# A change to a kernel

A Trainium2 kernel in Tile. Each change is traced through the code before it is run; then its result is given, and at the end why.

## The inputs

From the reference program:

~~~python
D_MODEL = 1024
BATCH = 1
SEQ = 256
DEPTH = 2
D_MIX = D_MODEL
HEAD_DIM = 64
RET_HEADS = 4
RET_WIDTH = RET_HEADS * HEAD_DIM
RET_CHUNK = 128
ROPE_BASE = 10000.0
NSA_HEADS = 8
NSA_KV_HEADS = 2
NSA_GROUP = NSA_HEADS // NSA_KV_HEADS
NSA_WIDTH = NSA_HEADS * HEAD_DIM
NSA_KV_WIDTH = NSA_KV_HEADS * HEAD_DIM
CMP_LEN = 32
CMP_STRIDE = 16
SEL_LEN = 64
N_SELECT = 16
WINDOW = 512
NSA_QBLOCK = 64
N_BRANCH = 3
FORCE_SCORE = 1.0e4
LRU_WIDTH = D_MIX - RET_WIDTH - NSA_WIDTH
LRU_BLOCKS = 4
LRU_BLOCK_DIM = LRU_WIDTH // LRU_BLOCKS
CONV_WIDTH = 4
LRU_C = 8.0
DEEPNORM_ALPHA = (2.0 * DEPTH) ** 0.25
DEEPNORM_BETA = (8.0 * DEPTH) ** -0.25
LN_EPS = 1e-5
IN_SIZES = (RET_WIDTH,) * 4 + (NSA_WIDTH,) + (NSA_KV_WIDTH,) * 6 + (NSA_WIDTH, NSA_HEADS * N_BRANCH, LRU_WIDTH, LRU_WIDTH)
D_IN = sum(IN_SIZES)
IN_SPLIT_POINTS = tuple(int(v) for v in np.cumsum(IN_SIZES)[:-1])
N_MIXERS = 2
DSW_GROUPS = ((128, 1), (512, 4), (2048, 16))
DSW_N_GROUPS = len(DSW_GROUPS)
def setup_inputs(seed=0):
    out = dict(first_inputs(seed))
    for name, value in second_inputs(seed + 1).items():
        if name != "x":
            out[name + "_2"] = value
    return out
def setup_inputs(seed=0):
    import zlib
    import numpy as np
    out = dict(_drawn_inputs(seed))
    spreads = {}
    factors = {'nsa_cmp_pos': 4.6,
     'lru_conv_b': 4.727,
     'lru_b_a': 8.0,
     'lru_b_x': 8.0,
     'norm_mix_2': 6.167,
     'norm_ffn_2': 3.516,
     'a_q_gain_2': 8.0,
     'a_k_gain_2': 8.0,
     'b_q_gain_2': 8.0,
     'b_k_gain_2': 8.0}
    for name, (base, spread) in spreads.items():
        noise = np.random.default_rng([zlib.crc32(name.encode()), seed]).standard_normal(out[name].shape)
        drawn = base * np.exp(spread * noise) if base else spread * noise
        out[name] = __import__('jax').numpy.asarray(drawn.astype(out[name].dtype))
    for name, factor in factors.items():
        out[name] = (out[name] * factor).astype(out[name].dtype)
    return out
~~~

## The kernel

This version passes the check below. Parts that the changes do not touch are left out, as marked.

~~~python
import math
from contextlib import ExitStack
import numpy as np
import concourse.bass as bass
import concourse.tile as tile
from concourse import mybir
F32 = mybir.dt.float32
F32R = mybir.dt.float32r
AF = mybir.ActivationFunctionType
OP = mybir.AluOpType
AX = mybir.AxisListType
S, D, DEPTH, DFF = 256, 1024, 2, 4096
ALPHA = (2.0 * DEPTH) ** 0.25
LN_EPS, RMS_EPS = 1e-5, 1e-6
NEG = -1e30
BIG = 3.0e38
NSA_C0 = 1024
REL_BUCKETS, REL_MAX = 32, 2048
def _pair(c0):
    return np.concatenate([np.r_[c0 + 64 * r:c0 + 64 * r + 64, c0 + 64 * (4 + r):c0 + 64 * (4 + r) + 64]
                           for r in range(4)])
def _chunks():
# ... lines 23 to 64 left out
CHUNKS = _chunks()
# ... lines 66 to 69 left out
W_TOTAL = _o
T_COS, T_SIN, T_NSIN = 0, 64, 128
T_VT, T_CM, T_DEC, T_MASK, T_BD = 192, 240, 272, 1296, 1552
T_N = 1560
P_POS, P_CW, P_CB, P_BA, P_BX, P_LAM, P_GAIN, P_G = 0, 128, 144, 148, 152, 156, 160, 164
P_N = 196
def _wrow(name, l, r):
    if name == "w_out" and 2 <= r < 6:
        return _pair(256)[(r - 2) * 128:(r - 1) * 128]
    return np.arange(r * 128, r * 128 + 128)
def _pack_weights(inp):
    w = np.empty(W_TOTAL, np.float32)
    for k, (a, l, rows, cols) in CHUNKS.items():
        off, nk, n = OFFS[k]
        m = 64 * nk * n
        for i in range(2):
            r = np.stack([_wrow(a, l, x) for x in rows[i * nk // 2:(i + 1) * nk // 2]], axis=1)
            w[off + i * m:off + i * m + m] = np.asarray(inp[a])[l][r.reshape(-1)][:, cols].reshape(-1)
    return w
# ... lines 89 to 116 left out
def _bucket(dist):
    n = np.maximum(dist, 0)
    nf = np.maximum(n, 1).astype(np.float32)
    half = REL_BUCKETS // 2
    large = half + (np.log(nf / np.float32(half)) / np.float32(math.log(REL_MAX / half))
                    * np.float32(REL_BUCKETS - half)).astype(np.int32)
    return np.where(n < half, n, np.minimum(large, REL_BUCKETS - 1))
def _onehot():
    m = np.arange(256)
    parts = [(2 * (127 - m) + 1, 1, 128), (2 * (127 - m), 1, 128), (2 * (127 - m) - 1, 1, 128),
             (2 * (127 - m), 4, 512), (2 * (127 - m), 16, 2048), (255 - np.arange(384), 1, 2048)]
    cols = []
    for d, dilation, window in parts:
        o = np.zeros((33, len(d)), np.float32)
        ok = (d >= 0) & (d <= window) & (d % dilation == 0)
        o[np.where(ok, _bucket(d), 32), np.arange(len(d))] = 1.0
        cols.append(o)
    return np.concatenate(cols, axis=1)
# ... lines 135 to 152 left out
def _pack(inp):
# ... lines 154 to 156 left out
    for l in range(DEPTH):
        for i, n in enumerate(("lru_w_a", "lru_w_x")):
            for b in range(4):
                o = 64 * (b % 2)
# ... lines 161 to 164 left out
    return {
# ... lines 166 to 168 left out
        "par": _pack_params(f),
        "tab": _table(),
        "onehot": _onehot(),
        "rel": rel,
# ... lines 173 to 178 left out
    def __init__(self, halves, per, n):
        self.halves, self.per, self.n = halves, per, n
    def of(self, k, part):
        i, j = divmod(k, self.per)
        return self.halves[i][part][:, j * self.n:(j + 1) * self.n]
    def h(self, k):
        return self.of(k, 0)
    def l(self, k):
        return self.of(k, 1)
BANKS = {"acc": 2, "o": 1, "s": 3, "t": 2}
OUT_TAGS = ('acc', 'acc', 'o', 't')
EARLY = (0,)
HYB = [
    ("s A1.0 A1.1 turn.1 turn.0 ksw tab A3.0 A3.1 kvc cmp nq0 A2.0 lx A2.1 nq1 br.1 br.0 ret brt.1 brt.0 "
     "conv1 retn conv0 a2.1 rett a3.0 a1.1 ng0 lg a0.1 a3.1 lru ng1 O0.0 y1 a2.0 a1.0 y3 a0.0 y2 O1.0 O2.0 "
     "x O0.1 [ O3.0 S0 O2.1 O1.1 R0.0 O3.1 R0.1 ] S1 R1.0 R1.1"),
    ("A1.0 A3.0 A1.1 kvc nq1 nq0 A3.1 A2.0 turn.0 A2.1 turn.1 cmp ret retn ksw br.0 br.1 brt.0 a3.0 a0.0 "
     "brt.1 a2.0 rett a0.1 [ ng0 ] a1.0 a1.1 lx conv1 conv0 lg lru y2 a2.1 ng1 a3.1 O0.0 O2.0 y3 O3.0 y1 "
     "O1.0 O2.1 x S0 O1.1 O0.1 R0.0 O3.1 S1 R0.1 R1.0 R1.1")]
DSW = ("b0 k0.0 q0.0 k0.1 q0.1 b1 k1.0 v0.0 k1.1 v0.1 q1.0 q1.1 a0.0 v1.0 a0.1 v1.1 k2.0 b2 k2.1 a1.0 q2.0 a1.1 "
    "q2.1 v2.0 v2.1 k3.0 b3 k3.1 a2.0 q3.0 a2.1 q3.1 v3.0 v3.1 O0.0 a3.0 a3.1 [ O1.0 O0.1 R0.0 O1.1 R0.1 "
    "R1.0 R1.1 ]")
MOBA = ("b0 q0.0 b1 q0.1 v0 q1.0 a0.0.0 q1.1 a0.0.1 a0.1.1 v1 a0.1.0 b2 q2.0 a1.0.0 a1.1.1 q2.1 a1.0.1 v2 a1.1.0 "
    "q3.0 b3 a2.0.0 a2.0.1 q3.1 a2.1.1 v3 a2.1.0 a3.0.0 O0.0 a3.1.0 O1.0 a3.0.1 O2.0 a3.1.1 O0.1 O3.0 O1.1 O2.1 [ R0.0 "
    "O3.1 R0.1 R1.0 R1.1 ]")
FFN = " ".join(["E r U1 U2"] + [f"D{c}.0 D{c}.1" + (f" U{c + 3}" if c < 13 else "") for c in range(14)]
               + ["D14.0 D15.0 [ D14.1 R0.0 D15.1 R0.1 ] R1.0 R1.1"])
FFN = [FFN, FFN]
TLSIM = True
LN_ACT = (False, False)
W_BUFS = 8
R_BUFS = 3
WARM = 48
E2_BUFS = 5
Y_BUFS = 4
V_BUFS = 3
PR_BUFS = 3
PT_BUFS = 3
PR2_BUFS = 5
PT2_BUFS = 5
LONG_BUFS = 4
def body(ctx, tc, a, out, stop=None):
    nc = tc.nc
    V, A, T, G = nc.vector, nc.scalar, nc.tensor, nc.gpsimd
    wts = a["wts"]
    cst = ctx.enter_context(tc.tile_pool(name="cst", bufs=1))
    wp = ctx.enter_context(tc.tile_pool(name="wp", bufs=3))
    ap_ = ctx.enter_context(tc.tile_pool(name="act", bufs=1))
    sp = ctx.enter_context(tc.tile_pool(name="small", bufs=3))
    ctx1 = ctx.enter_context(ExitStack())
    one = ctx1.enter_context(tc.tile_pool(name="block1", bufs=1))
    ps = ctx.enter_context(tc.tile_pool(name="ps", bufs=4, space=bass.MemoryType.PSUM))
    dr = ctx.enter_context(tc.tile_pool(name="dr", bufs=1, space=bass.MemoryType.DRAM))
    def e2(name="e2"):
        return ap_.tile([128, 512], F32, name=name, tag="e2", bufs=E2_BUFS)
    def bank(tag, name):
        return ps.tile([128, 512], F32, name=name, tag=tag, bufs=BANKS[tag])
    def small(n, name):
        return sp.tile([128, n], F32, name=name, tag=name)
    def load_half(key, i, pieces=1):
        off, nk, n = OFFS[key]
        m = nk // 2 * n
        h = wp.tile([128, 1024], F32R, name="wh", tag="wh", bufs=W_BUFS)
        l = wp.tile([128, 1024], F32R, name="wl", tag="wl", bufs=W_BUFS)
        rt = wp.tile([128, 1024], F32, name="wr", tag="wr", bufs=R_BUFS)
        w = m // pieces
        for c in range(0, m, w):
            raw = rt[:, c:c + w]
            nc.sync.dma_start(raw, bass.AP(tensor=wts.tensor, offset=wts.offset + off + i * 128 * m + c,
                                           ap=[[m, 128], [1, w]]))
            split(h[:, c:c + w], l[:, c:c + w], raw)
        return h, l
    def load(key):
        off, nk, n = OFFS[key]
        return Chunk([load_half(key, i) for i in range(2)], nk // 2, n)
    def mm3(o, sh, sl, mh, ml, start, stop):
        T.matmul(o, sh, mh, start=start, stop=False)
        T.matmul(o, sh, ml, start=False, stop=False)
        T.matmul(o, sl, mh, start=False, stop=stop)
    def new_xT():
        x = ap_.tile([128, 8, 2, S], F32R, name="x", tag="x")
        return x[:, :, 0], x[:, :, 1], x
    def split(h, l, src):
        A.activation(h, src, AF.Copy)
        V.tensor_tensor(l, src, h.bitcast(F32), op=OP.subtract)
    zero = cst.tile([128, 128], mybir.dt.bfloat16, name="zero")
# ... lines 265 to 276 left out
    ident = cst.tile([128, 128], F32, name="ident")
    tab = one.tile([128, T_N], F32, name="tab")
    par = cst.tile([128, P_N], F32, name="par")
# ... lines 280 to 282 left out
    xn = [cst.tile([128, D], F32, name=f"xn{t}") for t in range(2)]
    rel = cst.tile([33, 24], F32, name="rel")
    mask = tab[:, T_MASK:T_MASK + 256]
    nhalf = cst.tile([128, 16], F32, name="nhalf")
    G.memset(nhalf, -0.5)
    half = cst.tile([128, 2], F32, name="half")
    G.memset(half, 0.0)
    for hd in range(2):
        G.memset(half[64 * hd:64 * hd + 64, hd:hd + 1], 1.0)
    bias_d = dr.tile([8, 1280], F32, name="bias_d")
    bias_m = dr.tile([16, 384], F32, name="bias_m")
    sp4 = cst.tile([128, 4], F32, name="sp4")
    nsp4 = cst.tile([128, 4], F32, name="nsp4")
    hb = cst.tile([128, 8], F32, name="hb")
    gains = cst.tile([128, 2], F32, name="gains")
    def behind(dst, src):
        G.tensor_copy(dst[:1, :1], src[:1, :1])
    def tables(src):
        behind(tab[:, T_DEC:], src)
        nc.sync.dma_start(tab[:, T_DEC:], a["tab"][:, 128 + T_DEC:])
# ... lines 303 to 325 left out
    def biases(_):
        nc.sync.dma_start(rel, a["rel"])
        for c, n, h, m, dst in ((0, 512, 0, 8, bias_d[:, :512]), (512, 256, 0, 8, bias_d[:, 512:768]),
                                (768, 256, 8, 8, bias_d[:, 768:1024]), (1024, 256, 16, 8, bias_d[:, 1024:]),
                                (1280, 384, 0, 16, bias_m)):
            oh = e2("oh")
            nc.sync.dma_start(oh[:33, :n], a["onehot"][:, c:c + n])
            b_ps = bank("t", "bps")
            T.matmul(b_ps[:m, :n], rel[:, h:h + m], oh[:33, :n], start=True, stop=True)
            b_sb = e2("bsb")
            A.activation(b_sb[:m, :n], b_ps[:m, :n], AF.Copy)
            nc.sync.dma_start(dst, b_sb[:m, :n])
    def bias_rows(dst, src, row):
        n, w = dst.shape[1:]
        step = src.shape[1] if w == 256 else 256
        src = src[row:row + 1, :]
        for b in range(4):
            nc.sync.dma_start(dst[32 * b:32 * b + 32],
                              bass.AP(tensor=src.tensor, offset=src.offset + 96 - 32 * b,
                                      ap=[[1, 32], [step, n], [1, w]]))
        V.stream_shuffle(dst, dst, [31 - i for i in range(32)])
    def a_proj(chunks, out_, t, parity=False):
        ks = [(c, k) for c in chunks for k in range(2 * c.per)]
        q = slice(t, S, 2) if parity else slice(t * 128, t * 128 + 128)
        for i, (c, k) in enumerate(ks):
            mm3(out_, xh[:, i, q], xl[:, i, q], c.h(k), c.l(k), i == 0, i == len(ks) - 1)
    def b_proj(c, j, o):
        for k in range(8):
            q = slice(j * 128, j * 128 + 128)
            T.matmul(o, c.h(k)[:, q], xh[:, k], start=k == 0, stop=False)
            T.matmul(o, c.h(k)[:, q], xl[:, k], start=False, stop=False)
            T.matmul(o, c.l(k)[:, q], xh[:, k], start=False, stop=k == 7)
    def b_wide(c, j, o):
        q = slice(j * 128, j * 128 + 128)
        for k in range(8):
            T.matmul(o, c.h(k)[:, q], xb[:, k], start=k == 0, stop=False)
            T.matmul(o[:, 0], c.l(k)[:, q], xh[:, k], start=False, stop=k == 7)
    def b_pair(key, name):
        c = load(key)
        o = bank("acc", name)
        for j in range(2):
            b_proj(c, j, o[:, j * 256:(j + 1) * 256])
        return o
    def rpow(o, v, n):
        G.tensor_tensor(o, v, nhalf[:, :n], op=OP.pow)
    def new_y():
        return (ap_.tile([128, 2, S], F32R, name="yh", tag="yh", bufs=Y_BUFS),
                ap_.tile([128, 2, S], F32R, name="yl", tag="yl", bufs=Y_BUFS))
    def accumulators():
        x = [bank(t, "o") for t in OUT_TAGS]
        return [x[:2], x[2:]]
    def out_steps(keys, ys):
        os_, cs, n = [None, None], {}, len(keys)
        def part(i, t):
            if i not in cs:
                cs[i] = load(keys[i])
            first, last = os_[t] is None, not any(x[1] == t for x in left - {(i, t)})
            left.discard((i, t))
            if first:
                os_[t] = [bank(x, "o") for x in OUT_TAGS[2 * t:2 * t + 2]]
            c, (yh, yl) = cs[i], ys[i]
            q = slice(t * 128, t * 128 + 128)
            for k in range(2):
                for hf in range(2):
                    w = slice(hf * 512, hf * 512 + 512)
                    mm3(os_[t][hf], yh[:, k, q], yl[:, k, q], c.h(k)[:, w], c.l(k)[:, w],
                        first and k == 0, last and k == 1)
        left = {(i, t) for i in range(n) for t in range(2)}
        return os_, {f"O{i}.{t}": (lambda i=i, t=t: part(i, t)) for i in range(n) for t in range(2)}
    def run(steps, order):
        with ExitStack() as s:
            for x in order.split():
                if x == "[":
                    s.enter_context(tc.manual_schedule(engines={T.engine}))
                elif x == "]":
                    s.close()
                else:
                    steps.pop(x)()
        assert not steps, steps
    def softmax_unit(scores, width, gate=None):
        ng = len(scores)
        pr = pool.tile([128, 512], F32, name="pr", tag="pr", bufs=PR_BUFS if pool is one else PR2_BUFS)
        nm, dn = small(4, "anm"), small(4, "adn")
        groups = [slice(i * width, i * width + width) for i in range(ng)]
        c = ng * width
        for i, parts in enumerate(scores):
            w = width // len(parts)
            for j, (y, m) in enumerate(parts):
                V.tensor_tensor_reduce(pr[:, i * width + j * w:i * width + j * w + w], y, m, -1.0,
                                       nm[:, i:i + 1] if j else BIG, OP.add, OP.min, nm[:, i:i + 1])
        for i, g in enumerate(groups):
            A.activation(pr[:, g], pr[:, g], AF.Exp, scale=-1.0, bias=nm[:, i:i + 1], accum_out=dn[:, i:i + 1])
        V.reciprocal(dn[:, :ng], dn[:, :ng])
        if gate is not None:
            V.tensor_tensor(dn[:, :ng], dn[:, :ng], gate, op=OP.mult)
        for i, g in enumerate(groups):
            V.tensor_scalar(pr[:, g], pr[:, g], dn[:, i:i + 1], None, op0=OP.mult)
        pt = pool.tile([128, 512], F32, name="pt", tag="pt", bufs=PT_BUFS if pool is one else PT2_BUFS)
        tp = bank("t", "atp")
        for j in range(0, c, 128):
            T.transpose(tp[:, j:j + 128], pr[:, j:j + 128], ident)
        A.activation(pt[:, :c], tp[:, :c], AF.Copy)
        return pt
    def halves_split(h, l, src):
        for hd in range(2):
            A.activation(h[hd], src, AF.Copy, scale=half[:, hd:hd + 1])
        for hd in range(2):
            V.scalar_tensor_tensor(l[hd], src, half[:, hd:hd + 1], h[hd].bitcast(F32), op0=OP.mult, op1=OP.subtract)
    pool = one
    kz = [one.tile([128, 2, 2, S], F32R, name=n, tag=n, bufs=1) for n in ("kh", "kl")]
    def hybrid(l, nxt, before):
        nonlocal xh, xl, xb
        ys = [new_y() for _ in range(4)]
        qkT = one.tile([128, 4, S], F32, name="qkT", tag="qkT", bufs=1)
        qh, ql = (one.tile([128, 4, S], F32R, name=n, tag=n, bufs=1) for n in ("qh", "ql"))
        v = one.tile([128, 2, 256], F32, name="nv", tag="nv", bufs=1)
        rv = one.tile([128, 2, 256], F32, name="rv", tag="rv", bufs=1)
        rg, vcb, *att = (one.tile([128, 2, S], F32, name=n, tag="long", bufs=LONG_BUFS)
                         for n in ("rg", "vcb", "att", "att"))
        vcb = vcb.rearrange("p k s -> p (k s)")
        pcT = one.tile([128, S], F32, name="pcT", tag="pcT", bufs=1)
        kch, kcl = (one.tile([128, 32], F32R, name=n, tag=n, bufs=1) for n in ("kch", "kcl"))
        mem, w, gate = {}, {}, [None] * 2
        if l == 0:
            w["A1"] = first
        def proj(n, t, cols):
            if n not in w:
                w[n] = [load((n, l, i)) for i in (0, 1)]
            o = bank("acc", n + "o")
            a_proj(w[n], o[:, :cols], t)
            return o
        def rotary(t):
            o = proj("A1", t, 512)
            cos, sin, nsin = (tab[:, c + 32 * t:c + 32 * t + 32] for c in (T_COS, T_SIN, T_NSIN))
            t1, t2 = e2("rot1"), e2("rot2")
            src = o.rearrange("p (h c d) -> p h c d", c=2, d=32)
            V.tensor_tensor(t1.rearrange("p (h d) -> p h d", d=32), o.rearrange("p (h d) -> p h d", d=32),
                            cos[:, None, :].to_broadcast([128, 16, 32]), op=OP.mult)
            t2v = t2.rearrange("p (h c d) -> p h c d", c=2, d=32)
            V.tensor_tensor(t2v[:, :, 0], src[:, :, 1], nsin[:, None, :].to_broadcast([128, 8, 32]), op=OP.mult)
            V.tensor_tensor(t2v[:, :, 1], src[:, :, 0], sin[:, None, :].to_broadcast([128, 8, 32]), op=OP.mult)
            V.tensor_tensor(t1, t1, t2, op=OP.add)
            mem["rot", t] = t1
        def turned(t):
            t1 = mem.pop(("rot", t))
            tp = bank("t", "rtp")
            for j in range(4):
                T.transpose(tp[:, j * 128:(j + 1) * 128], t1[:, j * 128:(j + 1) * 128], ident)
            A.activation(qkT[:, :, t * 128:t * 128 + 128], tp.rearrange("p (j s) -> p j s", j=4), AF.Copy)
        def ret_values(t):
            o = proj("A2", t, 512)
            A.activation(rv[:, t], o[:, :256], AF.Copy)
            A.activation(rg[:, t], o[:, 256:], AF.Tanh, scale=0.5)
            V.scalar_tensor_tensor(rg[:, t], rg[:, t], 1.0, o[:, 256:], op0=OP.add, op1=OP.mult)
        def nsa_values(t):
            o = proj("A3", t, 280)
            A.activation(v[:, t], o[:, :256], AF.Copy)
            g = gate[t] = small(24, "gate")
            A.activation(g, o[:, 256:280], AF.Tanh, scale=0.5)
            V.scalar_tensor_tensor(g, g, 1.0, tab[:, T_VT + 24 * t:T_VT + 24 * t + 24], op0=OP.add, op1=OP.mult)
        def cmp_rows():
            cw = mem["cw"] = []
            for kv in range(2):
                cw.append(one.tile([128, 1024], F32, name="cw", tag="big", bufs=2))
# ... lines 490 to 503 left out
        def keys():
            o = b_pair(("B", l, "ksw"), "ksw")
            halves_split(*([x[:, g] for g in range(2)] for x in kz), o.rearrange("p (b s) -> p b s", b=2))
        def queries(i):
            o = b_pair(("B", l, f"nq{i}"), "nq")
            hi, lo = (x[:, 2 * i:2 * i + 2].rearrange("p j s -> p (j s)") for x in (qh, ql))
            A.activation(hi, o, AF.Copy, scale=0.125)
            V.scalar_tensor_tensor(lo, o, 0.125, hi.bitcast(F32), op0=OP.mult, op1=OP.subtract)
# ... lines 512 to 540 left out
        def ret_turned():
            yn = mem.pop("yn")
            ytp = bank("t", "ytp")
            for t in range(2):
                for j in range(2):
                    T.transpose(ytp[:, j * 256 + t * 128:j * 256 + t * 128 + 128],
                                yn[:, t * 256 + j * 128:t * 256 + j * 128 + 128], ident)
            split(ys[0][0], ys[0][1], ytp.rearrange("p (k s) -> p k s", k=2))
        def compress():
# ... lines 550 to 556 left out
            kcb = one.tile([128, 32], F32, name="kcb", tag="kcb", bufs=1)
# ... lines 558 to 568 left out
        def branch(t):
# ... lines 570 to 573 left out
            pc = mem["pc", t] = one.tile([128, 8, 16], F32, name="pc", tag="pc", bufs=2)
# ... lines 575 to 586 left out
        def branch_turned(t):
            pc = mem.pop(("pc", t))
            pcp = bank("t", "pcp")
            T.transpose(pcp[:, :128], pc.rearrange("p h n -> p (h n)"), ident)
            A.activation(pcT[:, t * 128:t * 128 + 128], pcp[:, :128], AF.Copy)
        def attention(r, t):
            n = 128 * (t + 1)
            q = slice(t * 128, t * 128 + 128)
            hs = range(2)
            m = mask[:, 256 - n:]
            if t == 0:
                gt = gate[0].rearrange("p (g r b) -> p g r b", g=2, r=4)[:, :, r, 1:]
                s = bank("s", "as")
                mm3(s.rearrange("p (g b n) -> p g b n", g=2, b=2), qh[:, r, q], ql[:, r, q],
                    *(x[:, :, :, :128] for x in kz), True, True)
                pt = softmax_unit([[(s[:, n * i:n * i + n], m)] for i in range(4)], n, gt)
                pts = [pt[:, :256], pt[:, 256:512]]
            else:
                pts = []
                for g in hs:
                    s = bank("s", "as")
                    mm3(s.rearrange("p (b n) -> p b n", b=2), qh[:, r, q], ql[:, r, q], *(x[:, g] for x in kz),
                        True, True)
                    pts.append(softmax_unit([[(s[:, n * i:n * i + n], m)] for i in range(2)], n,
                                            gate[1][:, 3 * (4 * g + r) + 1:3 * (4 * g + r) + 3]))
            op = bank("o", "nop")
            T.matmul(op[:, :128], vcb[:, r * 128:(r + 1) * 128], pcT[:, q], start=True, stop=False)
            for b in range(2):
                for j in range(t + 1):
                    for g in hs:
                        c = b * n + j * 128
                        T.matmul(op[64 * g:64 * g + 64, :128], v[:, j, 128 * b + 64 * g:128 * b + 64 * g + 64],
                                 pts[g][:, c:c + 128], start=False, stop=b == 1 and j == t)
            A.activation(att[r // 2][:, r % 2, q], op[:, :128], AF.Copy, scale=0.5)
        def lru_rows():
            bdw = mem["bdw"] = one.tile([128, 512], F32, name="bdw", tag="long", bufs=LONG_BUFS)
            nc.sync.dma_start(bdw, a["bd"][:, l * 512:l * 512 + 512])
            o = b_pair(("B", l, "lx"), "lx")
            lxp = mem["lxp"] = one.tile([128, 2, 260], F32, name="lxp", tag="lxp", bufs=1)
            G.memset(lxp[:, :, :4], 0.0)
            A.activation(lxp[:, :, 4:], o.rearrange("p (j s) -> p j s", j=2), AF.Copy)
            mem["xc"], mem["la"], mem["lt"], mem["li"] = (
                one.tile([128, 512], F32, name=n, tag="lru", bufs=4) for n in ("xc", "la", "lt", "li"))
        def conv(j):
            bdw, lxp, xc, la, lt, li = (mem[n] for n in ("bdw", "lxp", "xc", "la", "lt", "li"))
            q = slice(j * 256, j * 256 + 256)
            c = P_CW + 8 * l + 4 * j
            V.tensor_scalar(xc[:, q], lxp[:, j, 4:260], par[:, c + 3:c + 4], par[:, P_CB + 2 * l + j:P_CB + 2 * l + j + 1],
                            op0=OP.mult, op1=OP.add)
            for k in (2, 1, 0):
                V.scalar_tensor_tensor(xc[:, q], lxp[:, j, 1 + k:257 + k], par[:, c + k:c + k + 1], xc[:, q],
                                       op0=OP.mult, op1=OP.add)
            gp = bank("t", "lgp")
            for i in range(2):
                b0 = i * 256 + j * 128
                T.matmul(gp[:, i * 256:(i + 1) * 256], bdw[:, b0:b0 + 128], xc[:, q], start=True, stop=True)
            cj = 2 * l + j
            th = e2("lth")
            A.activation(th[:, :256], gp[:, :256], AF.Tanh, scale=0.5, bias=hb[:, cj:cj + 1])
            A.activation(li[:, q], gp[:, 256:], AF.Tanh, scale=0.5, bias=hb[:, 4 + cj:5 + cj])
            A.activation(la[:, q], th[:, :256], AF.Exp, scale=nsp4[:, cj:cj + 1], bias=nsp4[:, cj:cj + 1])
            A.activation(lt[:, q], th[:, :256], AF.Tanh, scale=sp4[:, cj:cj + 1], bias=sp4[:, cj:cj + 1])
        def lru():
            xc, la, lt, li = (mem[n] for n in ("xc", "la", "lt", "li"))
            a2 = e2("a2")
            A.activation(a2, la, AF.Square)
            V.scalar_tensor_tensor(lt, a2, 1.0, lt, op0=OP.add, op1=OP.mult)
            A.activation(lt, lt, AF.Sqrt, scale=0.25)
            V.scalar_tensor_tensor(li, li, 1.0, xc, op0=OP.add, op1=OP.mult)
            V.tensor_tensor(li, li, lt, op=OP.mult)
            for j in range(2):
                q = slice(j * 256, j * 256 + 256)
                V.tensor_tensor_scan(lt[:, q], la[:, q], li[:, q], 0.0, op0=OP.mult, op1=OP.add)
        def silu2(n):
            o = b_pair(("B", l, n), n)
            th = mem[n] = one.tile([128, 512], F32, name=n + "t", tag="gt", bufs=3)
            A.activation(th, o, AF.Tanh, scale=0.5)
            V.scalar_tensor_tensor(th, th, 1.0, o, op0=OP.add, op1=OP.mult)
        def gated(n, i):
            th, (yh, yl) = mem.pop(n), (x.rearrange("p k s -> p (k s)") for x in ys[i])
            if i == 1:
                V.scalar_tensor_tensor(th, mem["lt"], 0.5, th, op0=OP.mult, op1=OP.mult)
            else:
                V.tensor_tensor(th, th, att[i - 2].rearrange("p k s -> p (k s)"), op=OP.mult)
            split(yh, yl, th)
        def stats(t):
            if not gb:
                for nme in ("lng", "lnb"):
                    gb.append(one.tile([128, 1024], F32, name="lngb", tag="big", bufs=2))
                    src = a[nme][l]
                    nc.sync.dma_start(gb[-1], bass.AP(tensor=src.tensor, offset=src.offset, ap=[[0, 128], [1, D]]))
                xT.extend(new_xT())
            nm, rs = small(1, "lnm"), small(1, "lrs")
            if LN_ACT[t]:
                sm, sq = small(2, "lsm"), small(2, "lsq")
                for hf, q in enumerate(halves):
                    V.scalar_tensor_tensor(xn[t][:, q], xn[t][:, q], ALPHA, os_[t][hf], op0=OP.mult, op1=OP.add,
                                           accum_out=sm[:, hf:hf + 1])
                V.tensor_scalar(nm, sm[:, 0:1], sm[:, 1:2], -1.0 / D, op0=OP.add, op1=OP.mult)
                for hf, q in enumerate(halves):
                    A.activation(e2("lnq"), xn[t][:, q], AF.Square, bias=nm, accum_out=sq[:, hf:hf + 1])
                V.tensor_scalar(rs, sq[:, 0:1], sq[:, 1:2], 1.0 / D, op0=OP.add, op1=OP.mult)
                V.tensor_scalar(rs, rs, LN_EPS, None, op0=OP.add)
                sub = OP.add
            else:
                st, mv = small(12, "lst"), small(2, "lmv")
                for hf, q in enumerate(halves):
                    V.scalar_tensor_tensor(xn[t][:, q], xn[t][:, q], ALPHA, os_[t][hf], op0=OP.mult, op1=OP.add)
                    V.bn_stats(st[:, 6 * hf:6 * hf + 6], xn[t][:, q])
                V.bn_aggr(mv, st)
                V.tensor_scalar(rs, mv[:, 1:2], LN_EPS, None, op0=OP.add)
                nm, sub = mv[:, 0:1], OP.subtract
            rpow(rs, rs, 1)
            mem["norm", t] = nm, rs, sub
        def norm(t, hf):
            q = halves[hf]
            nm, rs, sub = mem["norm", t]
            V.scalar_tensor_tensor(xn[t][:, q], xn[t][:, q], nm, gb[0][:, q], op0=sub, op1=OP.mult)
            V.scalar_tensor_tensor(xn[t][:, q], xn[t][:, q], rs, gb[1][:, q], op0=OP.mult, op1=OP.add)
            transposed(xT, t, hf, nxt)
        halves = [slice(hf * 512, hf * 512 + 512) for hf in range(2)]
        gb, xT = [], []
        os_, steps = out_steps([("O", l, i) for i in range(4)], ys)
        for t in range(2):
            steps |= {f"A1.{t}": lambda t=t: rotary(t), f"turn.{t}": lambda t=t: turned(t),
                      f"A2.{t}": lambda t=t: ret_values(t), f"A3.{t}": lambda t=t: nsa_values(t),
                      f"nq{t}": lambda t=t: queries(t), f"br.{t}": lambda t=t: branch(t),
                      f"brt.{t}": lambda t=t: branch_turned(t), f"conv{t}": lambda t=t: conv(t),
                      f"ng{t}": lambda t=t: silu2(f"ng{t}"), f"y{2 + t}": lambda t=t: gated(f"ng{t}", 2 + t),
                      f"S{t}": lambda t=t: stats(t), f"R{t}.0": lambda t=t: norm(t, 0), f"R{t}.1": lambda t=t: norm(t, 1)}
            for r in range(4):
                steps[f"a{r}.{t}"] = lambda r=r, t=t: attention(r, t)
        steps |= {"kvc": cmp_rows, "ksw": keys, "ret": ret_sums, "retn": ret_norm, "rett": ret_turned,
                  "cmp": compress, "lx": lru_rows, "lru": lru, "lg": lambda: silu2("lg"),
                  "y1": lambda: gated("lg", 1), "x": lambda: before(att[0][:, 0])}
        if l == 0:
            steps |= {"tab": lambda: tables(kz[0].bitcast(F32)[:64, 0, 0]), "s": setup}
        run(steps, HYB[l])
        xh, xl, xb = xT
    def transposed(xT, t, hf, gi):
# ... lines 727 to 732 left out
        if gi is None:
            return split(h, l, tv)
        g = [par[:, P_G + 8 * gi + 4 * hf + j:P_G + 8 * gi + 4 * hf + j + 1] for j in range(4)]
        for j in range(4):
            A.activation(h[:, j], tv[:, j], AF.Copy, scale=g[j])
        for j in range(4):
            V.scalar_tensor_tensor(l[:, j], tv[:, j], g[j], h[:, j].bitcast(F32), op0=OP.mult, op1=OP.subtract)
    def rms(name):
        out_ = []
        for t in range(2):
            sq, ss, r = e2("sq"), small(2, name + "s"), small(1, name)
            for hf in range(2):
                A.activation(sq, xn[t][:, hf * 512:hf * 512 + 512], AF.Square, accum_out=ss[:, hf:hf + 1])
            V.tensor_tensor(r, ss[:, 0:1], ss[:, 1:2], op=OP.add)
            V.tensor_scalar(r, r, 1.0 / D, RMS_EPS, op0=OP.mult, op1=OP.add)
            rpow(r, r, 1)
            out_.append(r)
        return out_
    def new_q():
        return [pool.tile([128, 3, S], F32R, name=n, tag=n, bufs=2) for n in ("aqh", "aql")]
    def new_keys(shape):
        return [pool.tile(shape, F32R, name=n, tag=n, bufs=2) for n in ("akh", "akl")]
    def scaled_split(h, l, src, g):
        A.activation(h, src, AF.Copy, scale=g)
        V.scalar_tensor_tensor(l, src, g, h.bitcast(F32), op0=OP.mult, op1=OP.subtract)
    def head_norm(src, n, r, r2, name):
        ms, sq, o = small(n, name + "ms"), e2("qsq"), e2("qn")
        by = "p (h d) -> p h d"
        A.activation(o[:, :n * 64], src, AF.Copy)
        src = o[:, :n * 64]
        A.activation(sq[:, :n * 64], src, AF.Square)
# ... lines 764 to 770 left out
    def squares(r, name):
        out_ = []
        for t in range(2):
            r2 = small(1, name)
            V.tensor_scalar(r2, r[t], r[t], 1.0 / 64, op0=OP.mult, op1=OP.mult)
            out_.append(r2)
        return out_
    def values(pairs, yh, yl):
        op = bank("o", "aop")
        n = len(pairs[0])
        for i in range(n):
            for hd in range(2):
                T.matmul(op[64 * hd:64 * hd + 64, :128], pairs[hd][i][0], pairs[hd][i][1], start=i == 0, stop=i == n - 1)
        split(yh, yl, op[:, :128])
    def residual_steps(os_, scale, gi):
        xT = []
        def add(t, hf):
            if gi is not None and not xT:
                xT.extend(new_xT())
            q = slice(hf * 512, hf * 512 + 512)
            if scale is None:
                V.tensor_tensor(xn[t][:, q], xn[t][:, q], os_[t][hf], op=OP.add)
            else:
                V.scalar_tensor_tensor(xn[t][:, q], os_[t][hf], scale[t], xn[t][:, q], op0=OP.mult, op1=OP.add)
            if gi is not None:
                transposed(xT, t, hf, gi)
            else:
                nc.sync.dma_start(out[t * 128:t * 128 + 128, q], xn[t][:, q])
        return xT, {f"R{t}.{hf}": (lambda t=t, hf=hf: add(t, hf)) for t in range(2) for hf in range(2)}
    def dsw(r, gi):
        nonlocal xh, xl, xb
        ro = []
        def deviations():
            if not ro:
                o = bank("t", "ro")
                for t in range(2):
                    for u in range(2):
                        T.matmul(o[64 * t:64 * t + 64, u:u + 1], ident[:, u::2], r[t], start=True, stop=True)
                rp = small(2, "rp")
                A.activation(rp, o[:, :2], AF.Copy)
                ro.extend([rp[:, 0:1], rp[:, 1:2]])
            return ro
        r2 = squares(r, "r2")
        ys = [new_y() for _ in range(2)]
        mem = {}
        def biased(s):
            mem["b", s] = bias = pool.tile([128, 10, 128], F32, name="bias", tag="bias", bufs=2)
            bias_rows(bias, bias_d, 2 * s)
        def proj(n, s, t):
            if t == 0:
                mem["w", n, s] = [load(("d" + n, s, j)) for j in (0, 1)]
                mem[n, s] = (pool.tile([128, 2, 384], F32, name="dv", tag="v", bufs=V_BUFS) if n == "v" else
                             new_q() if n == "q" else new_keys([128, 3, 2, 2, 128]))
            o = bank("acc", "d" + n)[:, :384]
            a_proj(mem["w", n, s], o, t, n == "v")
            dst = mem[n, s]
            if n == "v":
                return A.activation(dst[:, t], o, AF.Copy, scale=deviations()[t])
            x = head_norm(o, 6, r[t], r2[t], "d")
            tp = bank("t", "dtp")
            for j in range(3):
                T.transpose(tp[:, j * 128:j * 128 + 128], x[:, j * 128:j * 128 + 128], ident)
            c = slice(t * 64, t * 64 + 64)
            if n == "q":
                for u in range(2):
                    scaled_split(*(x.rearrange("p g (u s) -> p g u s", u=2)[:, :3, u, c] for x in dst),
                                 tp[:, :384].rearrange("p (j i u) -> p j u i", j=3, u=2)[:, :, u], gains[:, 0:1])
            else:
                for u in range(2):
                    halves_split(*([x[:, :, u, hd, c] for hd in range(2)] for x in dst),
                                 tp[:, :384].rearrange("p (j i u) -> p j u i", j=3, u=2)[:, :, u])
        def attend(s, t):
            bias, (qh, ql), (kh, kl), v = (mem[x, s] for x in "bqkv")
            yh, yl = ys[s // 2]
            q = slice(t * 128, t * 128 + 128)
            pairs = []
            s0, s1 = (bank("s", "as").rearrange("p (h u c) -> p h u c", h=2, u=2) for _ in range(2))
            mm3(s0, qh[:, 0, q], ql[:, 0, q], *(x[:, 0].rearrange("p u h c -> p h u c") for x in (kh, kl)), True, True)
            for g in (1, 2):
                mm3(s1[:, :, g - 1], qh[:, g, q], ql[:, g, q], kh[:, g, t], kl[:, g, t], True, True)
            for hd in range(2):
                x = bias[:, 5 * hd:5 * hd + 5].rearrange("p b c -> p (b c)")
                pt = softmax_unit([[(y[:, hd].rearrange("p u c -> p (u c)"), x[:, c:c + 256])
                                    for y, c in ((s0, 128 * (1 - t)), (s1, 384))]], 512)
                pairs.append([(v[:, u, 128 * g + 64 * hd:128 * g + 64 * hd + 64], pt[:, 128 * j:128 * j + 128])
                              for j, (u, g) in enumerate(((0, 0), (1, 0), (t, 1), (t, 2)))])
            values(pairs, yh[:, s % 2, t::2], yl[:, s % 2, t::2])
        os_, steps = out_steps([("do", j) for j in range(2)], ys)
        for s in range(4):
            steps[f"b{s}"] = lambda s=s: biased(s)
            for t in range(2):
                steps |= {f"{n}{s}.{t}": lambda n=n, s=s, t=t: proj(n, s, t) for n in "qkv"}
                steps[f"a{s}.{t}"] = lambda s=s, t=t: attend(s, t)
        xT, more = residual_steps(os_, None, gi)
        run(steps | more, DSW)
        if xT:
            xh, xl, xb = xT
    def moba(r, gi):
        nonlocal xh, xl, xb
        r2 = squares(r, "r2")
        ys = [new_y() for _ in range(4)]
        mem = {}
        def biased(s):
            mem["b", s] = bias = pool.tile([128, 4, 256], F32, name="mbias", tag="bias", bufs=2)
            bias_rows(bias, bias_m, 4 * s)
        def proj(s, t):
            if t == 0:
                mem["w", s] = [load(("mqk", s, j)) for j in (0, 1)]
                mem["q", s] = new_q()
                mem["k", s] = new_keys([128, 2, 2, S])
            o = bank("acc", "mqk")
            a_proj(mem["w", s], o, t)
            x = head_norm(o, 8, r[t], r2[t], "m")
            tp = bank("t", "mtp")
            for j in range(4):
                T.transpose(tp[:, j * 128:j * 128 + 128], x[:, j * 128:j * 128 + 128], ident)
            tv = tp.rearrange("p (j s) -> p j s", j=4)
            q = slice(t * 128, t * 128 + 128)
            scaled_split(*(x[:, :2, q] for x in mem["q", s]), tv[:, 0:2], gains[:, 1:2])
            halves_split(*([x[:, :, hd, q] for hd in range(2)] for x in mem["k", s]), tv[:, 2:4])
        def mv(s):
            v = mem["v", s] = pool.tile([128, 2, 384], F32, name="mv", tag="v", bufs=V_BUFS)
            c = load(("mv", s))
            o = bank("acc", "mv")
            for t in range(2):
                a_proj([c], o[:, t * 256:t * 256 + 256], t)
                A.activation(v[:, t, :256], o[:, t * 256:t * 256 + 256], AF.Copy, scale=r[t])
        def attend(s, p, t):
            bias, (qh, ql), k, v = (mem[x, s] for x in "bqkv")
            yh, yl = ys[s]
            n = 128 * (t + 1)
            q = slice(t * 128, t * 128 + 128)
            sc = bank("s", "as")
            mm3(sc[:, :2 * n].rearrange("p (h n) -> p h n", h=2), qh[:, p, q], ql[:, p, q],
                *(x[:, p, :, :n] for x in k), True, True)
            pt = softmax_unit([[(sc[:, n * hd:n * hd + n], bias[:, 2 * p + hd, 256 - n:])] for hd in range(2)], n)
            pairs = [[(v[:, j, 128 * p + 64 * hd:128 * p + 64 * hd + 64],
                       pt[:, hd * n + j * 128:hd * n + j * 128 + 128]) for j in range(t + 1)]
                     for hd in range(2)]
            values(pairs, yh[:, p, q], yl[:, p, q])
        os_, steps = out_steps([("mo", j) for j in range(4)], ys)
        for s in range(4):
            steps |= {f"b{s}": lambda s=s: biased(s), f"v{s}": lambda s=s: mv(s)}
            for t in range(2):
                steps[f"q{s}.{t}"] = lambda s=s, t=t: proj(s, t)
                for p in range(2):
                    steps[f"a{s}.{p}.{t}"] = lambda s=s, p=p, t=t: attend(s, p, t)
        xT, more = residual_steps(os_, None, gi)
        run(steps | more, MOBA)
        if xT:
            xh, xl, xb = xT
    def ffn(i, gi):
        nonlocal xh, xl, xb
        os_ = accumulators()
        hid, w2 = {}, {}
        def up(c):
            w = load(("f1", i, c))
            yh, yl = hid[c] = new_y()
            z = e2("fz")
            for j in range(2):
                o = bank("s", "f1").rearrange("p (b s) -> p b s", b=2)
                b_wide(w, j, o)
                zj = z[:, j * 256:j * 256 + 256]
                A.activation(zj, o[:, 1], AF.Copy)
                V.tensor_tensor(zj, zj, o[:, 0], op=OP.add)
            V.scalar_tensor_tensor(z, z, 0.0, z, op0=OP.max, op1=OP.mult)
            split(yh.rearrange("p k s -> p (k s)"), yl.rearrange("p k s -> p (k s)"), z)
        def up_early(cs):
            ws = [load(("f1", i, c)) for c in cs]
# ... lines 940 to 953 left out
        def down(c, t):
            yh, yl = hid[c]
            w = w2[c]
            q = slice(t * 128, t * 128 + 128)
            for hf in range(2):
                for k in range(2):
                    x = slice(hf * 512, hf * 512 + 512)
                    mm3(os_[t][hf], yh[:, k, q], yl[:, k, q], w.h(k)[:, x], w.l(k)[:, x],
                        c == 0 and k == 0, c == 15 and k == 1)
        def down_step(c, t):
            if c not in w2:
                w2[c] = load(("f2", i, c))
            down(c, t)
        def norms():
            for x in rms("r"):
                q = small(1, "fr2")
                V.tensor_tensor(q, x, x, op=OP.mult)
                r2.append(q)
        r2 = []
        xT, steps = residual_steps(os_, r2, gi)
# ... lines 974 to 979 left out
    def dump():
        for t in range(2):
            nc.sync.dma_start(out[t * 128:t * 128 + 128, :], xn[t])
    def load_x(src):
        for t in range(2):
            behind(xn[t], src)
            nc.sync.dma_start(xn[t], a["xn"][t])
# ... lines 987 to 993 left out
    pool = ctx.enter_context(tc.tile_pool(name="block2", bufs=1, reuse_waits="tile"))
# ... lines 995 to 1004 left out
def build(arrays, stop=None):
    import concourse.bacc as bacc
    nc = bacc.Bacc("TRN2", target_bir_lowering=False, num_devices=1)
    aps = {n: nc.dram_tensor("in_" + n, x.shape, mybir.dt.from_np(x.dtype), kind="ExternalInput").ap()
           for n, x in arrays.items()}
    out = nc.dram_tensor("out_0", (S, D), F32, kind="ExternalOutput").ap()
    with tile.TileContext(nc, schedule_with_timeline_sim=TLSIM) as tc:
        with ExitStack() as ctx:
            body(ctx, tc, aps, out, stop)
    return nc
def kernel(**inputs):
    from concourse.bass_utils import run_bass_kernel_spmd
    arrays = _pack(inputs)
    nc = build(arrays)
    r = run_bass_kernel_spmd(nc, [{"in_" + n: x for n, x in arrays.items()}], core_ids=[0])
    return r.results[0]["out_0"].reshape(1, S, D)
~~~

## The check

Each version is built for the chip and then run in the instruction-level simulator with its race detector on. The run must end, and the outputs must be finite and agree with the reference within bounds. A version can fail by a data race, a semaphore race, a deadlock, NaN or inf, wrong values, a read of memory that it has not written, or a refusal by the build. The simulator fills memory that was never written with NaN and refuses most reads of bytes that still belong to an earlier tile. Tile gives a tile its slot at its first write; tiles of one tag take their slots in the order in which the code first writes them, while other ready work may be reordered; a deadlock over slots is found when the kernel is built. The race detector takes semaphore waits and drains, with what follows from them, as order. Queue order serves between TensorE's matmuls and transposes, except in the row-tile case below; on another engine it does not order a compute instruction's write after an earlier compute instruction's read, whatever the distance. It also counts as data races, when nothing orders them, two engines on one PSUM bank and 32-partition quadrant, reads included; two matmuls from different row tiles of one tiling mode into one bank and quadrant; and two Pool instructions in which different Q7 cores both read or both write the same 16 partitions, the cores being counted from each operand's start partition. A wait on an engine's compute instruction covers its earlier compute instructions. Most reads of SBUF or PSUM bytes last written under another tensor's name are refused, padding included.

## Change 1, to the kernel above

~~~diff
--- before.py
+++ after.py
@@ -189,18 +189,10 @@
 OUT_TAGS = ('acc', 'acc', 'o', 't')
 EARLY = (0,)
 HYB = [
-    ("s A1.0 A1.1 turn.1 turn.0 ksw tab A3.0 A3.1 kvc cmp nq0 A2.0 lx A2.1 nq1 br.1 br.0 ret brt.1 brt.0 "
-     "conv1 retn conv0 a2.1 rett a3.0 a1.1 ng0 lg a0.1 a3.1 lru ng1 O0.0 y1 a2.0 a1.0 y3 a0.0 y2 O1.0 O2.0 "
-     "x O0.1 [ O3.0 S0 O2.1 O1.1 R0.0 O3.1 R0.1 ] S1 R1.0 R1.1"),
-    ("A1.0 A3.0 A1.1 kvc nq1 nq0 A3.1 A2.0 turn.0 A2.1 turn.1 cmp ret retn ksw br.0 br.1 brt.0 a3.0 a0.0 "
-     "brt.1 a2.0 rett a0.1 [ ng0 ] a1.0 a1.1 lx conv1 conv0 lg lru y2 a2.1 ng1 a3.1 O0.0 O2.0 y3 O3.0 y1 "
-     "O1.0 O2.1 x S0 O1.1 O0.1 R0.0 O3.1 S1 R0.1 R1.0 R1.1")]
-DSW = ("b0 k0.0 q0.0 k0.1 q0.1 b1 k1.0 v0.0 k1.1 v0.1 q1.0 q1.1 a0.0 v1.0 a0.1 v1.1 k2.0 b2 k2.1 a1.0 q2.0 a1.1 "
-    "q2.1 v2.0 v2.1 k3.0 b3 k3.1 a2.0 q3.0 a2.1 q3.1 v3.0 v3.1 O0.0 a3.0 a3.1 [ O1.0 O0.1 R0.0 O1.1 R0.1 "
-    "R1.0 R1.1 ]")
-MOBA = ("b0 q0.0 b1 q0.1 v0 q1.0 a0.0.0 q1.1 a0.0.1 a0.1.1 v1 a0.1.0 b2 q2.0 a1.0.0 a1.1.1 q2.1 a1.0.1 v2 a1.1.0 "
-    "q3.0 b3 a2.0.0 a2.0.1 q3.1 a2.1.1 v3 a2.1.0 a3.0.0 O0.0 a3.1.0 O1.0 a3.0.1 O2.0 a3.1.1 O0.1 O3.0 O1.1 O2.1 [ R0.0 "
-    "O3.1 R0.1 R1.0 R1.1 ]")
+    "s A1.0 A1.1 turn.1 turn.0 ksw tab A3.0 A3.1 kvc cmp nq0 A2.0 nq1 A2.1 lx br.1 br.0 ret brt.1 brt.0 conv1 retn conv0 a2.1 rett a2.0 ng0 a3.1 lg w2 a3.0 ng1 lru a1.1 w3 O0.0 a1.0 y1 a0.1 w1 a0.0 y3 O1.0 x O3.0 w0 y2 O0.1 [ O2.0 S0 O2.1 O1.1 R0.0 O3.1 R0.1 ] S1 R1.0 R1.1",
+    "A1.0 A3.0 A1.1 kvc nq1 nq0 A3.1 A2.0 turn.0 A2.1 turn.1 cmp ret retn ksw br.0 br.1 brt.0 a3.0 brt.1 a3.1 rett [ ng0 ] a2.0 w3 a2.1 lx conv1 conv0 w2 lg a1.0 lru a1.1 w1 ng1 y3 a0.0 O0.0 a0.1 O3.0 y1 O1.0 w0 y2 O0.1 x O2.0 S0 O1.1 O3.1 R0.0 O2.1 S1 R0.1 R1.0 R1.1"]
+DSW = "b0 k0.0 q0.0 k0.1 q0.1 b1 k1.0 v0.0 k1.1 v0.1 q1.0 q1.1 a0.0 v1.0 a0.1 v1.1 k2.0 b2 k2.1 w0 a1.0 q2.0 a1.1 q2.1 w1 v2.0 v2.1 k3.0 b3 k3.1 a2.0 q3.0 a2.1 q3.1 w2 v3.0 v3.1 a3.0 O0.0 a3.1 O0.1 w3 [ O1.0 R0.0 O1.1 R0.1 R1.0 R1.1 ]"
+MOBA = "b0 q0.0 b1 q0.1 v0 q1.0 a0.0.0 a0.0.1 q1.1 a0.1.1 w0.0 v1 a0.1.0 b2 q2.0 w0.1 a1.0.0 a1.0.1 q2.1 a1.1.1 w1.0 v2 a1.1.0 w1.1 q3.0 b3 a2.0.0 a2.0.1 q3.1 w2.0 a2.1.1 v3 a2.1.0 a3.0.0 w2.1 O0.0 a3.0.1 O1.0 a3.1.1 w3.0 a3.1.0 O2.0 w3.1 O0.1 O3.0 O1.1 O2.1 [ R0.0 O3.1 R0.1 R1.0 R1.1 ]"
 FFN = " ".join(["E r U1 U2"] + [f"D{c}.0 D{c}.1" + (f" U{c + 3}" if c < 13 else "") for c in range(14)]
                + ["D14.0 D15.0 [ D14.1 R0.0 D15.1 R0.1 ] R1.0 R1.1"])
 FFN = [FFN, FFN]
@@ -213,9 +205,9 @@
 Y_BUFS = 4
 V_BUFS = 3
 PR_BUFS = 3
-PT_BUFS = 3
-PR2_BUFS = 5
-PT2_BUFS = 5
+PT_BUFS = 7
+PR2_BUFS = 3
+PT2_BUFS = 7
 LONG_BUFS = 4
 def body(ctx, tc, a, out, stop=None):
     nc = tc.nc
@@ -609,15 +601,20 @@
                         True, True)
                     pts.append(softmax_unit([[(s[:, n * i:n * i + n], m)] for i in range(2)], n,
                                             gate[1][:, 3 * (4 * g + r) + 1:3 * (4 * g + r) + 3]))
+            mem["pt", r, t] = pts
+        def weighted(r):
             op = bank("o", "nop")
-            T.matmul(op[:, :128], vcb[:, r * 128:(r + 1) * 128], pcT[:, q], start=True, stop=False)
-            for b in range(2):
-                for j in range(t + 1):
-                    for g in hs:
-                        c = b * n + j * 128
-                        T.matmul(op[64 * g:64 * g + 64, :128], v[:, j, 128 * b + 64 * g:128 * b + 64 * g + 64],
-                                 pts[g][:, c:c + 128], start=False, stop=b == 1 and j == t)
-            A.activation(att[r // 2][:, r % 2, q], op[:, :128], AF.Copy, scale=0.5)
+            T.matmul(op[:, :256], vcb[:, r * 128:(r + 1) * 128], pcT, start=True, stop=False)
+            for t in range(2):
+                pts = mem.pop(("pt", r, t))
+                for b in range(2):
+                    for j in range(t + 1):
+                        for g in range(2):
+                            c = 128 * (b * (t + 1) + j)
+                            T.matmul(op[64 * g:64 * g + 64, 128 * t:128 * t + 128],
+                                     v[:, j, 128 * b + 64 * g:128 * b + 64 * g + 64],
+                                     pts[g][:, c:c + 128], start=False, stop=b == 1 and j == t)
+            A.activation(att[r // 2][:, r % 2], op[:, :256], AF.Copy, scale=0.5)
         def lru_rows():
             bdw = mem["bdw"] = one.tile([128, 512], F32, name="bdw", tag="long", bufs=LONG_BUFS)
             nc.sync.dma_start(bdw, a["bd"][:, l * 512:l * 512 + 512])
@@ -625,8 +622,9 @@
             lxp = mem["lxp"] = one.tile([128, 2, 260], F32, name="lxp", tag="lxp", bufs=1)
             G.memset(lxp[:, :, :4], 0.0)
             A.activation(lxp[:, :, 4:], o.rearrange("p (j s) -> p j s", j=2), AF.Copy)
-            mem["xc"], mem["la"], mem["lt"], mem["li"] = (
-                one.tile([128, 512], F32, name=n, tag="lru", bufs=4) for n in ("xc", "la", "lt", "li"))
+            for n in (("xc", "la"), ("lt", "li")):
+                x = one.tile([128, 1024], F32, name=n[0], tag="big", bufs=2)
+                mem[n[0]], mem[n[1]] = x[:, :512], x[:, 512:]
         def conv(j):
             bdw, lxp, xc, la, lt, li = (mem[n] for n in ("bdw", "lxp", "xc", "la", "lt", "li"))
             q = slice(j * 256, j * 256 + 256)
@@ -716,6 +714,7 @@
                       f"S{t}": lambda t=t: stats(t), f"R{t}.0": lambda t=t: norm(t, 0), f"R{t}.1": lambda t=t: norm(t, 1)}
             for r in range(4):
                 steps[f"a{r}.{t}"] = lambda r=r, t=t: attention(r, t)
+                steps[f"w{r}"] = lambda r=r: weighted(r)
         steps |= {"kvc": cmp_rows, "ksw": keys, "ret": ret_sums, "retn": ret_norm, "rett": ret_turned,
                   "cmp": compress, "lx": lru_rows, "lru": lru, "lg": lambda: silu2("lg"),
                   "y1": lambda: gated("lg", 1), "x": lambda: before(att[0][:, 0])}
@@ -775,13 +774,15 @@
             V.tensor_scalar(r2, r[t], r[t], 1.0 / 64, op0=OP.mult, op1=OP.mult)
             out_.append(r2)
         return out_
-    def values(pairs, yh, yl):
+    def values(tiles):
         op = bank("o", "aop")
-        n = len(pairs[0])
-        for i in range(n):
-            for hd in range(2):
-                T.matmul(op[64 * hd:64 * hd + 64, :128], pairs[hd][i][0], pairs[hd][i][1], start=i == 0, stop=i == n - 1)
-        split(yh, yl, op[:, :128])
+        for t, pairs in enumerate(tiles):
+            n = len(pairs[0])
+            for i in range(n):
+                for hd in range(2):
+                    T.matmul(op[64 * hd:64 * hd + 64, 128 * t:128 * t + 128], pairs[hd][i][0], pairs[hd][i][1],
+                             start=i == 0, stop=i == n - 1)
+        return op[:, :256]
     def residual_steps(os_, scale, gi):
         xT = []
         def add(t, hf):
@@ -841,9 +842,8 @@
                                  tp[:, :384].rearrange("p (j i u) -> p j u i", j=3, u=2)[:, :, u])
         def attend(s, t):
             bias, (qh, ql), (kh, kl), v = (mem[x, s] for x in "bqkv")
-            yh, yl = ys[s // 2]
             q = slice(t * 128, t * 128 + 128)
-            pairs = []
+            pairs = mem["pt", s, t] = []
             s0, s1 = (bank("s", "as").rearrange("p (h u c) -> p h u c", h=2, u=2) for _ in range(2))
             mm3(s0, qh[:, 0, q], ql[:, 0, q], *(x[:, 0].rearrange("p u h c -> p h u c") for x in (kh, kl)), True, True)
             for g in (1, 2):
@@ -854,10 +854,13 @@
                                     for y, c in ((s0, 128 * (1 - t)), (s1, 384))]], 512)
                 pairs.append([(v[:, u, 128 * g + 64 * hd:128 * g + 64 * hd + 64], pt[:, 128 * j:128 * j + 128])
                               for j, (u, g) in enumerate(((0, 0), (1, 0), (t, 1), (t, 2)))])
-            values(pairs, yh[:, s % 2, t::2], yl[:, s % 2, t::2])
+        def weighted(s):
+            op = values([mem.pop(("pt", s, t)) for t in range(2)])
+            split(*(x[:, s % 2].rearrange("p (i u) -> p u i", u=2) for x in ys[s // 2]),
+                  op.rearrange("p (u i) -> p u i", u=2))
         os_, steps = out_steps([("do", j) for j in range(2)], ys)
         for s in range(4):
-            steps[f"b{s}"] = lambda s=s: biased(s)
+            steps |= {f"b{s}": lambda s=s: biased(s), f"w{s}": lambda s=s: weighted(s)}
             for t in range(2):
                 steps |= {f"{n}{s}.{t}": lambda n=n, s=s, t=t: proj(n, s, t) for n in "qkv"}
                 steps[f"a{s}.{t}"] = lambda s=s, t=t: attend(s, t)
@@ -897,17 +900,18 @@
                 A.activation(v[:, t, :256], o[:, t * 256:t * 256 + 256], AF.Copy, scale=r[t])
         def attend(s, p, t):
             bias, (qh, ql), k, v = (mem[x, s] for x in "bqkv")
-            yh, yl = ys[s]
             n = 128 * (t + 1)
             q = slice(t * 128, t * 128 + 128)
             sc = bank("s", "as")
             mm3(sc[:, :2 * n].rearrange("p (h n) -> p h n", h=2), qh[:, p, q], ql[:, p, q],
                 *(x[:, p, :, :n] for x in k), True, True)
             pt = softmax_unit([[(sc[:, n * hd:n * hd + n], bias[:, 2 * p + hd, 256 - n:])] for hd in range(2)], n)
-            pairs = [[(v[:, j, 128 * p + 64 * hd:128 * p + 64 * hd + 64],
-                       pt[:, hd * n + j * 128:hd * n + j * 128 + 128]) for j in range(t + 1)]
-                     for hd in range(2)]
-            values(pairs, yh[:, p, q], yl[:, p, q])
+            mem["pt", s, p, t] = [[(v[:, j, 128 * p + 64 * hd:128 * p + 64 * hd + 64],
+                                    pt[:, hd * n + j * 128:hd * n + j * 128 + 128]) for j in range(t + 1)]
+                                  for hd in range(2)]
+        def weighted(s, p):
+            op = values([mem.pop(("pt", s, p, t)) for t in range(2)])
+            split(ys[s][0][:, p], ys[s][1][:, p], op)
         os_, steps = out_steps([("mo", j) for j in range(4)], ys)
         for s in range(4):
             steps |= {f"b{s}": lambda s=s: biased(s), f"v{s}": lambda s=s: mv(s)}
@@ -915,6 +919,7 @@
                 steps[f"q{s}.{t}"] = lambda s=s, t=t: proj(s, t)
                 for p in range(2):
                     steps[f"a{s}.{p}.{t}"] = lambda s=s, p=p, t=t: attend(s, p, t)
+                    steps[f"w{s}.{p}"] = lambda s=s, p=p: weighted(s, p)
         xT, more = residual_steps(os_, None, gi)
         run(steps | more, MOBA)
         if xT:
~~~

### Trace

1. The diff, in order.
 - `HYB`, `DSW`, `MOBA`: new step orders with `w*` steps.
 - Constants: `PT_BUFS` 3 to 7, `PR2_BUFS` 5 to 3, `PT2_BUFS` 5 to 7.
 - `attention`: stores its `pts`. `weighted(r)` takes tag `o`, 256 columns, and writes `att[r // 2][:, r % 2]`.
 - `lru_rows`: xc/la and lt/li become halves of two `big` tiles; tag `lru` disappears.
 - `values`: handles both t in one `o` bank and returns `op[:, :256]`.
 - dsw and moba: `attend` stores pairs, `weighted` does the values and the split.

2. Space. A pt or pr tile is 128 x 512 fp32, 2048 bytes per partition. block1 gains 4 x 2048 = 8192 and loses four `lru` tiles, 8192; `big` already had two 4096-byte slots. block2 loses 2 x 2048 for pr and gains 2 x 2048 for pt. Net growth is zero in both pools.

3. Is the new hybrid accumulation correct? The first matmul, `vcb` against `pcT`, has `start=True` over all 128 partitions and columns 0:256, so every later `start=False` matmul finds its bits set. For t=0, c = 128*b gives 0 and 128. For t=1, c = 128*(2b + j) gives 0, 128, 256, 384. The old `b * n + j * 128` gives the same numbers. The outputs at partitions 0 and 64 are column tiles of full-K matmuls, not row tiles. The offsets hold.

4. Does the second `start=True` in `values` harm t=0? The Trainium skill's PSUM page says first_mm clears bits over bank and written quadrants, but not data. For t=0 all 2n matmuls are issued before t=1 begins, and the TensorE page states that matmuls complete in program order. Columns 0:128 are complete and keep their data. The dsw split maps column (u, i) to sequence position 2i+u, matching the old `t::2`; its PSUM input feeds ScalarE and VectorE, which may read PSUM. Values agree.

5. Pt slots in HYB[0], bufs 7, with t=1 costing two and t=0 one: a2.1 2, a2.0 3, a3.1 5, w2 leaves 2, a3.0 3, a1.1 5, w3 leaves 2, a1.0 3, a0.1 5, w1 leaves 2, a0.0 3, w0 leaves 0. HYB[1] peaks at 4. dsw holds 4 per s before its `w`. moba: a0.0.0, a0.0.1, a0.1.1 make 3, w0.0 leaves 1, a0.1.0 2, w0.1 0. None exceeds 7.

6. `big` order: cw, cw, then the lru pair written in conv, then the two lngb at S0. In the printed orders cmp precedes lx, and y1, the last reader of `mem["lt"]`, precedes S0 in both layers. The inner body of `cmp_rows` and `compress` is left out, but nothing printed forms a cycle.

7. Tag `o` has one slot: `BANKS = {"acc": 2, "o": 1, "s": 3, "t": 2}`. In the printed lines it serves `nop`, `aop` and, by `OUT_TAGS = ('acc', 'acc', 'o', 't')`, the accumulator of t=1: `os_[t] = [bank(x, "o") for x in OUT_TAGS[2 * t:2 * t + 2]]`. Every user of `nop` or `aop` must therefore come before the first `O*.1`. HYB[0]: w0 comes before O0.1. HYB[1]: w0, y2, O0.1. MOBA: w3.1, then O0.1. These three are clear.

8. DSW ends `a3.0 O0.0 a3.1 O0.1 w3 [ O1.0 R0.0 O1.1 R0.1 R1.0 R1.1 ]`. O0.1 is the first part with t=1, so it makes `os_[1]` and its first mm3 writes the `o` slot. ys[0] was filled by w0 and w1, so O0.1 itself can run. The next step, w3, calls `values`, whose `bank("o", "aop")` needs the same single slot.

9. Can that slot come free before w3? The accumulator is still to be written by O1.1 (i=1, t=1, `last`) and read by R1.0 and R1.1 through `os_[t][hf]`. O1.1 takes its stationary operands from `ys[1]`. `ys[s // 2]` for s=3 is ys[1], row 1, and its only writer is w3's `split`. So aop waits for R1.*, which wait for O1.1, which waits for the split of aop. The cycle is closed.

10. Could reordering put w3 first? Tiles of one tag are first written in code order, and O0.1's matmul precedes w3's. The previous order had a3.1, which then contained `values`, before O0.1's PSUM use conflicted: `O0.0 a3.0 a3.1 [ O1.0 O0.1`. The move of the value product out of a3.1 into w3 created the inversion. Nothing else frees tag `o`.

11. Remaining place: HYB[0] has `O1.0 x O3.0 w0`. Step x calls `before(att[0][:, 0])`; att[0][:, 0] is written only by w0, while w1 wrote only `att[0][:, 1]`. If `before` is `load_x` for l=0 (the call is left out), `behind` copies `src[:1, :1]` from bytes this tile has not written. That is a likely second fault, met when the kernel is simulated. `biases(_)` ignores its argument, so HYB[1] is unaffected, and there w0 precedes x anyway.

12. Weighing. The cycle over tag `o` in dsw rests wholly on printed lines and holds on every schedule; slot deadlocks are found while building, before any simulated read. The unwritten read in HYB[0] depends on an unseen call and would be reported later. The forecast is a deadlock found at build, in dsw's w3.

Verdict before the run: it deadlocks (chance of passing: 2 in 100).

### Result

The version deadlocked.

~~~text
DeadlockException: Deadlock detected!
Tile aop_5163 (needed by I-5164, InstMatmult from kernel.py::783) is waiting for a slot of tag 'o' of pool 'ps' (bufs=1); all of that tag's slots are held by o_5149.
Tile mbias_7355 (needed by I-7356, InstDMACopy from kernel.py::335) is waiting for a slot of tag 'bias' of pool 'block2' (bufs=2); all of that tag's slots are held by mbias_6886, mbias_6966.
Tile wh_5494 (needed by I-5498, InstActivation from kernel.py::254) is waiting for a slot of tag 'wh' (without tag= or offset=, a tile's tag is its name) of pool 'wp' (bufs=8); all of that tag's slots are held by wh_5184, wh_5190, wh_5282, wh_5288, wh_5382, wh_5388, wh_5438, wh_5444.
Tile wr_5538 (needed by I-5539, InstDMACopy from kernel.py::239) is waiting for a slot of tag 'wr' (without tag= or offset=, a tile's tag is its name) of pool 'wp' (bufs=3); all of that tag's slots are held by wr_5496, wr_5502, wr_5532.
If the tiles on a line above must be live at the same time, raise bufs= for their tag or give some of them another tag.
  line 1023, in kernel: nc = build(arrays)
  line 1016, in build: with tile.TileContext(nc, schedule_with_timeline_sim=TLSIM) as tc:
~~~

## Why change 1 failed

Another version passed the same check. Against the failing version (the hunks that bear on the fault; one other is left out):

~~~diff
--- before.py
+++ after.py
@@ -189,9 +189,9 @@
 OUT_TAGS = ('acc', 'acc', 'o', 't')
 EARLY = (0,)
 HYB = [
-    "s A1.0 A1.1 turn.1 turn.0 ksw tab A3.0 A3.1 kvc cmp nq0 A2.0 nq1 A2.1 lx br.1 br.0 ret brt.1 brt.0 conv1 retn conv0 a2.1 rett a2.0 ng0 a3.1 lg w2 a3.0 ng1 lru a1.1 w3 O0.0 a1.0 y1 a0.1 w1 a0.0 y3 O1.0 x O3.0 w0 y2 O0.1 [ O2.0 S0 O2.1 O1.1 R0.0 O3.1 R0.1 ] S1 R1.0 R1.1",
+    "s A1.0 A1.1 turn.1 turn.0 ksw tab A3.0 A3.1 kvc cmp nq0 A2.0 nq1 A2.1 lx br.1 br.0 ret brt.1 brt.0 conv1 retn conv0 a2.1 rett a2.0 ng0 a3.1 lg w2 a3.0 ng1 lru a1.1 w3 O0.0 a1.0 y1 a0.1 w1 a0.0 y3 O1.0 O3.0 w0 x y2 O0.1 [ O2.0 S0 O2.1 O1.1 R0.0 O3.1 R0.1 ] S1 R1.0 R1.1",
     "A1.0 A3.0 A1.1 kvc nq1 nq0 A3.1 A2.0 turn.0 A2.1 turn.1 cmp ret retn ksw br.0 br.1 brt.0 a3.0 brt.1 a3.1 rett [ ng0 ] a2.0 w3 a2.1 lx conv1 conv0 w2 lg a1.0 lru a1.1 w1 ng1 y3 a0.0 O0.0 a0.1 O3.0 y1 O1.0 w0 y2 O0.1 x O2.0 S0 O1.1 O3.1 R0.0 O2.1 S1 R0.1 R1.0 R1.1"]
-DSW = "b0 k0.0 q0.0 k0.1 q0.1 b1 k1.0 v0.0 k1.1 v0.1 q1.0 q1.1 a0.0 v1.0 a0.1 v1.1 k2.0 b2 k2.1 w0 a1.0 q2.0 a1.1 q2.1 w1 v2.0 v2.1 k3.0 b3 k3.1 a2.0 q3.0 a2.1 q3.1 w2 v3.0 v3.1 a3.0 O0.0 a3.1 O0.1 w3 [ O1.0 R0.0 O1.1 R0.1 R1.0 R1.1 ]"
+DSW = "b0 k0.0 q0.0 k0.1 q0.1 b1 k1.0 v0.0 k1.1 v0.1 q1.0 q1.1 a0.0 v1.0 a0.1 v1.1 k2.0 b2 k2.1 w0 a1.0 q2.0 a1.1 q2.1 w1 v2.0 v2.1 k3.0 b3 k3.1 a2.0 q3.0 a2.1 q3.1 w2 v3.0 v3.1 a3.0 O0.0 a3.1 w3 O0.1 [ O1.0 R0.0 O1.1 R0.1 R1.0 R1.1 ]"
 MOBA = "b0 q0.0 b1 q0.1 v0 q1.0 a0.0.0 a0.0.1 q1.1 a0.1.1 w0.0 v1 a0.1.0 b2 q2.0 w0.1 a1.0.0 a1.0.1 q2.1 a1.1.1 w1.0 v2 a1.1.0 w1.1 q3.0 b3 a2.0.0 a2.0.1 q3.1 w2.0 a2.1.1 v3 a2.1.0 a3.0.0 w2.1 O0.0 a3.0.1 O1.0 a3.1.1 w3.0 a3.1.0 O2.0 w3.1 O0.1 O3.0 O1.1 O2.1 [ R0.0 O3.1 R0.1 R1.0 R1.1 ]"
 FFN = " ".join(["E r U1 U2"] + [f"D{c}.0 D{c}.1" + (f" U{c + 3}" if c < 13 else "") for c in range(14)]
                + ["D14.0 D15.0 [ D14.1 R0.0 D15.1 R0.1 ] R1.0 R1.1"])
~~~

The message says `aop_5163` waits for tag `o` of pool `ps` (bufs=1) while `o_5149` holds it. The cause is the order `a3.0 O0.0 a3.1 O0.1 w3` in `DSW`. `O0.1` is the first part with t=1: it creates `os_[1]` from `OUT_TAGS[2:4]`, `'o'` and `'t'`, and its first matmul takes the only `o` slot (`BANKS` gives `"o": 1`).

That accumulator lives until `R1.0` reads `os_[1][0]`, after `O1.1`. `O1.1` reads both rows of `ys[1]`. Row 1 is written only by the split in `w3`, which reads the result of `values`, and `bank("o", "aop")` needs the slot. So `w3` waits for `R1.0`, `R1.0` for `O1.1`, and `O1.1` for `w3`. The deciding rule is stated in the section on the check, not in the message: tiles of one tag are first written in code order, so no reordering can put aop first.

The lines on `mbias`, `wh` and `wr` are likely work stalled behind this cycle; the message does not link them.

The repair's `a3.1 w3 O0.1` lets aop be written, split and released before `o` takes the slot. It cures the cycle. The printed hunks leave `values` and the single-slot tag unchanged, protected by that order.

On a chip. The build stops while the instructions are being ordered, so no program exists and nothing reaches a chip.

The trace in hindsight. Steps 8 and 9 decided it, and the message confirms the tag and both tiles. Step 9 is false in a detail: "read by R1.0 and R1.1 through `os_[t][hf]`". The `o` tile is `os_[1][0]`, read by `R1.0` only; `R1.1` reads `os_[1][1]` in tag `t`. The cycle still closes. Step 10 is false in "The move of the value product out of a3.1 into w3 created the inversion": the repair keeps that move and changes only the order, so placing `O0.1` before `w3` created it.

Step 11 rested on the left-out calls of `before`, and its exemption of `HYB[1]` through `biases` was a guess. Its order fact is right, and the passing version has `w0 x`, so it lacks that fault; the failure itself was not run. Step 6 rested partly on left-out `cmp_rows` and `compress`.

To carry over. When a change moves work into its own step in an order string, check for each one-slot PSUM tag that no step needing the slot comes after a long-lived accumulator took it while that accumulator's later parts depend on the step.
